# A change to a kernel

A Trainium2 kernel in Tile. Each change is traced through the code before it is run; then its result is given, and at the end why.

## The inputs

From the reference program:

~~~python
D_MODEL = 1024
BATCH = 1
SEQ = 256
DEPTH = 1
CHUNK = 64
SSM_INNER = 1024
SSM_HEAD_DIM = 64
SSM_HEADS = SSM_INNER // SSM_HEAD_DIM
SSM_GROUPS = 2
SSM_STATE = 128
SSM_CONV = 4
SSM_CONV_DIM = SSM_INNER + 2 * SSM_GROUPS * SSM_STATE
LRU_WIDTH = 1024
LRU_BLOCKS = 16
LRU_BLOCK = LRU_WIDTH // LRU_BLOCKS
LRU_CONV = 4
LRU_C = 8.0
FFN_DIM = 3072
FFN_CONV = 3
N_BRANCHES = 2
RMS_EPS = 1e-6
IN_SPLITS = (
    SSM_INNER,
    SSM_INNER + SSM_CONV_DIM,
    SSM_INNER + SSM_CONV_DIM + SSM_HEADS,
    SSM_INNER + SSM_CONV_DIM + SSM_HEADS + LRU_WIDTH,
    SSM_INNER + SSM_CONV_DIM + SSM_HEADS + 2 * LRU_WIDTH,
)
N_IN = SSM_INNER + SSM_CONV_DIM + SSM_HEADS + 2 * LRU_WIDTH + N_BRANCHES * D_MODEL
N_BRANCH = 4
BRANCH_W = D_MODEL // 2
DN_HEADS = 4
DN_DK = BRANCH_W // DN_HEADS
DN_DV = BRANCH_W // DN_HEADS
DN_CHUNK = 64
CONV_W = 4
GM_GROUPS = 4
GM_CH = BRANCH_W // GM_GROUPS
GM_CHUNK = 128
SW_HEADS = 8
SW_KV_HEADS = 2
SW_HD = BRANCH_W // SW_HEADS
def setup_inputs(seed=0):
    out = dict(first_inputs(seed))
    for name, value in second_inputs(seed + 1).items():
        if name != "x":
            out[name + "_2"] = value
    return out
def setup_inputs(seed=0):
    import zlib
    import numpy as np
    out = dict(_drawn_inputs(seed))
    spreads = {}
    factors = {'lru_br': 27.634,
     'lru_bi': 8.0,
     'gate_b': 7.344,
     'ffn_conv_b': 2.719,
     'norm_mem_2': 8.0,
     'gm_norm_2': 15.675,
     'sinks_2': 42.408,
     'a_log_2': 4.158,
     'dt_bias_2': 3.186,
     'dn_norm_2': 8.0,
     'spatial_b_2': 8.0}
    for name, (base, spread) in spreads.items():
        noise = np.random.default_rng([zlib.crc32(name.encode()), seed]).standard_normal(out[name].shape)
        drawn = base * np.exp(spread * noise) if base else spread * noise
        out[name] = __import__('jax').numpy.asarray(drawn.astype(out[name].dtype))
    for name, factor in factors.items():
        out[name] = (out[name] * factor).astype(out[name].dtype)
    return out
~~~

## The kernel

This version passes the check below. Parts that the changes do not touch are left out, as marked.

~~~python
from contextlib import ExitStack
import concourse.bass as bass
import concourse.tile as tile
from concourse import mybir
from concourse._compat import with_exitstack
from concourse.masks import make_identity
F32 = mybir.dt.float32
F32R = mybir.dt.float32r
AF = mybir.ActivationFunctionType
ALU = mybir.AluOpType
AX = mybir.AxisListType
P = 128
S = 256
D = 1024
NT = D // P
HW = 1024
EPS = 1e-6
NEG = -float(2.0**100)
NTP = 5
COLS = (
    ("mix_pre_norm", 8),
    ("ssm_conv_w", 48),
# ... lines 23 to 34 left out
    ("norm_pre_2", 8),
    ("norm_mem_2", 8),
    ("conv_w_2", 48),
    ("dn_norm_2", 1),
    ("gm_norm_2", 4),
)
COL = {}
NCOL = 0
# ... lines 43 to 45 left out
ROWS = (
# ... lines 47 to 53 left out
ROW = {}
NROW = 0
# ... lines 56 to 58 left out
class Weights:
    def __init__(self, tc, pool, chunks, raw_bufs, bufs):
        self.tc, self.nc, self.pool = tc, tc.nc, pool
        self.halves = [c[h] for c in chunks for h in range(2)]
        self.raw_bufs, self.bufs = raw_bufs, bufs
        self.nd = self.ns = self.i = 0
        self.raw, self.hl = {}, {}
        self.behind = None
        self.first = False
    def load(self, n):
        n = min(n, len(self.halves))
        while self.nd < n:
            j = self.nd
            raw = self.pool.tile([P, HW], F32, tag="wraw", name=f"wraw{j}", bufs=self.raw_bufs)
            self.nc.sync.dma_start(raw, self.halves[j])
            self.raw[j] = raw
            self.nd += 1
    def split(self, n):
        if self.first:
            with self.tc.high_priority():
                return self._split(n)
        if self.behind is None:
            return self._split(n)
        a, b = self.behind
        self.behind = None
        with self.tc.issue_after(a.ins), self.tc.issue_after(b.ins):
            self._split(n)
    def _split(self, n):
        nc = self.nc
        n = min(n, len(self.halves))
        while self.ns < n:
            j = self.ns
            self.load(j + self.raw_bufs)
            raw = self.raw.pop(j)
            hi = self.pool.tile([P, HW], F32R, tag="whi", name=f"whi{j}", bufs=self.bufs)
            lo = self.pool.tile([P, HW], F32R, tag="wlo", name=f"wlo{j}", bufs=self.bufs)
            nc.scalar.copy(hi, raw)
            nc.vector.tensor_tensor(out=lo, in0=raw, in1=hi.bitcast(F32), op=ALU.subtract)
            self.hl[j] = (hi, lo)
            self.ns += 1
    def next(self, kt=8):
        i = self.i
        self.i += 1
        self.split(2 * i + self.bufs)
        views = ([], [])
        for j in (2 * i, 2 * i + 1):
            for out, t in zip(views, self.hl.pop(j)):
                v = t.rearrange("p (k c) -> p k c", k=kt // 2)
                out += [v[:, k, :] for k in range(kt // 2)]
        return views
class Weave:
    def __init__(self, per_tick):
        self.tick, self.per_tick = 0, per_tick
        self.sides, self.events = {}, {}
    def event(self, name):
        self.events[name] = self.tick
    def add(self, name, gen):
        self.sides[name] = [gen, 0]
    def ready(self, w):
        if isinstance(w, tuple):
            return w[0] in self.events and self.tick >= self.events[w[0]] + w[1]
        return self.tick >= w
    def step(self, name):
        side = self.sides[name]
        try:
            w = next(side[0])
        except StopIteration:
            del self.sides[name]
            return
        side[1] = w if isinstance(w, tuple) else self.tick + w
    def join(self, name):
        while name in self.sides:
            w = self.sides[name][1]
            assert not isinstance(w, tuple) or w[0] in self.events, (name, w)
            self.step(name)
    def run(self, main):
        for w in main:
            if w is not None:
                self.join(w)
                continue
            self.tick += 1
            n = 0
            for name in list(self.sides):
                if n < self.per_tick and name in self.sides and self.ready(self.sides[name][1]):
                    self.step(name)
                    n += 1
@with_exitstack
def two_blocks_kernel(
    ctx: ExitStack,
    tc: tile.TileContext,
    x: bass.AP,
    mem: bass.AP,
    pcol: bass.AP,
    prow: bass.AP,
# ... lines 153 to 169 left out
):
    nc = tc.nc
    cp = ctx.enter_context(tc.tile_pool(name="cp", bufs=1))
    wp = ctx.enter_context(tc.tile_pool(name="wp", bufs=1))
    big = ctx.enter_context(tc.tile_pool(name="big", bufs=1))
    tp = ctx.enter_context(tc.tile_pool(name="tp", bufs=2))
    sm = ctx.enter_context(tc.tile_pool(name="sm", bufs=2))
    pp = ctx.enter_context(tc.tile_pool(name="pp", bufs=4, space=bass.MemoryType.PSUM))
    pm = ctx.enter_context(tc.tile_pool(name="pm", bufs=4, space=bass.MemoryType.PSUM))
    def bank(name):
        return pm.tile([P, 512], F32, tag="pm", name=name)
    def pbank(name):
        return pp.tile([P, 512], F32, tag="pp", name=name)
    def act8(tag, name, dt=F32, n=NT):
        return big.tile([P, n, S], dt, tag=tag, name=name)
    def tmp(name, n=512, tag="t", bufs=NTP):
        return tp.tile([P, n], F32, tag=tag, bufs=bufs, name=name)
    def v2(ap):
        return ap.rearrange("p (j t) -> p j t", j=2)
    def v4(ap):
        return ap.rearrange("p (h c) -> p h c", h=4)
# ... lines 191 to 204 left out
    W = Weights(tc, wp, chunks, 3, 5)
    X = big.tile([P, 2, D], F32, tag="X", name="X")
    nc.sync.dma_start(X[:, 0, :], x[0:P, :])
    nc.scalar.dma_start(X[:, 1, :], x[P : 2 * P, :])
    pc = cp.tile([P, NCOL], F32, name="pc")
    nc.sync.dma_start(pc, pcol)
    W.load(2)
    wsmall = cp.tile([P, 8, 24], F32, name="wsmall")
    nc.sync.dma_start(wsmall, wsm.rearrange("p (k c) -> p k c", k=8))
    W.load(3)
    pr = cp.tile([P, NROW], F32, name="pr")
    nc.sync.dma_start(pr, prow)
    def col(name, i):
        c = COL[name] + i
        return pc[:, c : c + 1]
    def row(name):
        r = ROW[name]
        return pr[:, r : r + dict(ROWS)[name]]
    ident = cp.tile([P, P], F32, name="ident")
    ident2r = cp.tile([P, 2 * P], F32R, name="ident2r")
    identr = ident2r[:, 0:P]
    one = cp.tile([P, P], F32, name="one1")
    triu = cp.tile([P, P], F32, name="triu")
    low2r = cp.tile([P, 2 * P], F32R, name="low2r")
    sel16 = cp.tile([32, 16], F32R, name="sel16")
    sel4 = cp.tile([8, 4], F32R, name="sel4")
    swmr = cp.tile([P, 3 * P], F32R, name="swmr")
    eps1 = cp.tile([P, 1], F32, name="eps1")
    epsq = cp.tile([P, 1], F32, name="epsq")
    warm = cp.tile([P, 1], F32, name="warm")
    def constants():
        nc.vector.memset(eps1, EPS)
        nc.vector.memset(epsq, EPS * 128.0)
        nc.scalar.sqrt(warm, eps1)
        make_identity(nc, ident)
        nc.gpsimd.memset(one, 1.0)
        nc.gpsimd.affine_select(
            out=triu, in_=one, compare_op=ALU.is_ge, fill=0.0, base=0,
            pattern=[[1, P]], channel_multiplier=-1,
        )
        tril = tmp("tril", P)
        nc.gpsimd.affine_select(
            out=tril, in_=one, compare_op=ALU.is_ge, fill=0.0, base=0,
            pattern=[[-1, P]], channel_multiplier=1,
        )
        for i in range(2):
            nc.vector.tensor_copy(ident2r[:, i * P : (i + 1) * P], ident)
        for sel, n in ((sel16, 16), (sel4, 4)):
            nc.vector.tensor_tensor(out=sel, in0=ident[0 : 2 * n, 0:n],
                                    in1=ident[0 : 2 * n, n : 2 * n], op=ALU.add)
        for i in range(2):
            nc.vector.tensor_scalar(low2r[:, i * P : (i + 1) * P], triu, -NEG, NEG,
                                    op0=ALU.mult, op1=ALU.add)
        for i in (0, 2):
            nc.vector.tensor_scalar(swmr[:, i * P : (i + 1) * P], tril, -NEG, NEG,
                                    op0=ALU.mult, op1=ALU.add)
        nc.vector.tensor_scalar(swmr[:, P : 2 * P], tril, NEG, None, op0=ALU.mult)
    def split(hi, lo, src):
        nc.scalar.copy(hi, src)
        nc.vector.tensor_tensor(out=lo, in0=src, in1=hi.bitcast(F32), op=ALU.subtract)
    def small_w(c0, n, nm):
        a = cp.tile([P, 8, 2 * n], F32R, name=f"{nm}a")
        split(a[:, :, 0:n], a[:, :, n : 2 * n], wsmall[:, :, c0 : c0 + n])
        return a
    def small_proj(o, hh, hl, a, n, nm):
        pf = bank(f"{nm}f")
        for k in range(8):
# ... lines 272 to 277 left out
        f = sm.tile([32, S], F32, tag="spf", name=f"{nm}_f", bufs=1)
# ... lines 279 to 281 left out
        for tt in range(2):
# ... lines 283 to 285 left out
        nc.vector.tensor_reduce(
            o, ps[:, 0 : 4 * n].rearrange("p (t a c) -> p t c a", t=2, a=2), axis=AX.X,
            op=ALU.add)
    def rows(o, cat, src, nm, wait):
        n = cat.shape[3]
        split(cat[:, :, 0, :], cat[:, :, 1, :], src)
        yield wait
        pT = bank(nm)
        for tt in range(2):
            nc.tensor.transpose(pT[0 : 2 * n, tt * P : (tt + 1) * P],
                                cat[:, tt].rearrange("p a n -> p (a n)").bitcast(F32), ident)
        nc.vector.tensor_copy(o[:, 0:S], pT[0 : 2 * n, 0:S])
        if o.shape[1] > S:
            nc.vector.tensor_copy(o[:, S : S + P], pT[0 : 2 * n, P:S])
    def softplus(o, v, n, nm):
        ab = sm.tile([P, n], F32, tag="spa", name=f"{nm}_ab", bufs=1)
        nc.vector.tensor_scalar(ab, v, -1.0, None, op0=ALU.mult)
        nc.vector.tensor_tensor(out=ab, in0=ab, in1=v, op=ALU.max)
        e = sm.tile([P, n], F32, tag="spe", name=f"{nm}_e", bufs=1)
        nc.scalar.activation(e, ab, AF.Exp, scale=-1.0)
        den = sm.tile([P, n], F32, tag="spd", name=f"{nm}_den", bufs=1)
        nc.vector.tensor_scalar(den, e, 2.0, None, op0=ALU.add)
        nc.vector.reciprocal(den, den)
        nc.vector.tensor_tensor(out=e, in0=e, in1=den, op=ALU.mult)
        s2 = sm.tile([P, n], F32, tag="sps", name=f"{nm}_s2", bufs=1)
        nc.vector.tensor_tensor(out=s2, in0=e, in1=e, op=ALU.mult)
        q = sm.tile([P, n], F32, tag="spq", name=f"{nm}_q", bufs=1)
        nc.vector.tensor_scalar(q, s2, 2.0 / 15.0, None, op0=ALU.mult)
        for c in (13, 11, 9, 7, 5, 3):
            nc.vector.scalar_tensor_tensor(
                q, in0=q, scalar=2.0 / c, in1=s2, op0=ALU.add, op1=ALU.mult)
        nc.vector.scalar_tensor_tensor(q, in0=q, scalar=2.0, in1=e, op0=ALU.add, op1=ALU.mult)
        nc.vector.scalar_tensor_tensor(o, in0=v, scalar=0.0, in1=q, op0=ALU.max, op1=ALU.add)
    def mm3(o, wh, wl, xh, xl, first, last):
        nc.tensor.matmul(o, wh, xh, start=first, stop=False)
        nc.tensor.matmul(o, wh, xl, start=False, stop=False)
        nc.tensor.matmul(o, wl, xh, start=False, stop=last)
    def proj_fm(name, xh, xl, kouter=False):
        wh, wl = W.next()
        if kouter:
            ps = [pbank(f"{name}_{j}")[:, 0:S] for j in range(2)]
            for k in range(8):
                for j in range(2):
                    f = slice(j * P, (j + 1) * P)
                    mm3(ps[j], wh[k][:, f], wl[k][:, f], xh[:, k, :], xl[:, k, :],
                        k == 0, k == 7)
                if k % 2 == 1 and k < 7:
                    yield
            return ps, None
        b = pbank(name)
        ps = [b[:, 0:S], b[:, S : 2 * S]]
        for j in range(2):
            f = slice(j * P, (j + 1) * P)
            for k in range(8):
                mm3(ps[j], wh[k][:, f], wl[k][:, f], xh[:, k, :], xl[:, k, :], k == 0, k == 7)
                if k % 4 == 3 and j + k < 8:
                    yield
        return ps, v2(b)
    def proj_tm(name, xk, nchunk, done, halve=False):
        w2 = (512, S if halve else 512)
        ps = [[(c0, pbank(f"{name}_{tt}{c0}")) for c0 in range(0, 512, w2[tt])]
              for tt in range(2)]
        for c in range(nchunk):
            wh, wl = W.next(4)
            for tt in range(2):
                t = slice(tt * P, (tt + 1) * P)
                for c0, b in ps[tt]:
                    q = slice(c0, c0 + w2[tt])
                    for k in range(4):
                        h, l = xk(4 * c + k)
                        mm3(b[:, 0 : w2[tt]], h[:, t], l[:, t], wh[k][:, q], wl[k][:, q],
                            c == 0 and k == 0, c == nchunk - 1 and k == 3)
                        if k == 1 and w2[tt] == 512:
                            yield
                    if c == nchunk - 1:
                        with tc.high_priority():
                            done(tt, c0, b[:, 0 : w2[tt]])
                    yield
    def rstd(o, ss, scale):
        nc.vector.tensor_tensor(out=o, in0=ss[:, 0:1], in1=ss[:, 1:2], op=ALU.add)
        i = nc.scalar.activation(o, o, AF.Sqrt, bias=eps1, scale=scale)
        nc.vector.reciprocal(o, o)
        return i
    def norm_tm(h, src, nm):
        rs = []
        for i, s in enumerate(src):
            ss = sm.tile([P, 2], F32, tag="nss", name=f"{nm}{i}_ss", bufs=4)
            sq = tmp(f"{nm}{i}_sq0")
            nc.scalar.activation(sq, s[:, 0:512], AF.Square, accum_out=ss[:, 0:1])
            sq = tmp(f"{nm}{i}_sq1")
            nc.vector.scalar_tensor_tensor(
                sq, in0=s[:, 512:1024], scalar=1.0, in1=s[:, 512:1024], op0=ALU.mult,
                op1=ALU.mult, accum_out=ss[:, 1:2])
            rs.append((sm.tile([P, 1], F32, tag="nr", name=f"{nm}{i}_r", bufs=4), ss))
        for (r, ss), s, o in zip(rs, src, h):
            a = rstd(r, ss, 1.0 / D)
            for g in range(2):
                q = slice(g * 512, (g + 1) * 512)
                b = nc.vector.tensor_scalar(o[:, q], s[:, q], r, None, op0=ALU.mult)
        return a, b
    def to_fm(h, hh, hl, wname, nm, wait, each=None):
        banks = [bank(f"{nm}_t{b}") for b in range(4)]
        for tt in range(2):
            for b in range(4):
                for j in range(2):
                    k = 2 * b + j
                    nc.tensor.transpose(banks[b][:, j * S + tt * P : j * S + (tt + 1) * P],
                                        h[:, tt, k * P : (k + 1) * P], ident)
            if tt == 0:
                yield wait
        with tc.high_priority():
            for b in range(4):
                two = [(2 * b + j, banks[b][:, j * S : (j + 1) * S]) for j in range(2)]
                for k, ps in two:
                    nc.scalar.activation(hh[:, k, :], ps, AF.Identity, scale=col(wname, k))
                for k, ps in two:
                    nc.vector.scalar_tensor_tensor(
                        hl[:, k, :], in0=ps, scalar=col(wname, k),
                        in1=hh[:, k, :].bitcast(F32), op0=ALU.mult, op1=ALU.subtract)
                if each:
                    each(b)
    def out_proj(nm, xk, nchunk, i, then):
        wrow = big.tile([P, D], F32, tag="wrow", name=f"{nm}_wrow")
        nc.sync.dma_start(wrow, post[i])
        O = big.tile([P, 2, D], F32, tag="b0", name=f"{nm}_O")
        ss = sm.tile([P, 2, 3], F32, tag="oss", name=f"{nm}_oss", bufs=1)
        nc.scalar.sqrt(warm, eps1)
        for g in range(2):
            def done(tt, c0, ps):
                n = ps.shape[1]
                i = g + c0 // S
                q = slice(g * 512 + c0, g * 512 + c0 + n)
                sq = tmp(f"{nm}_osq{g}{tt}{c0}", n)
                nc.scalar.activation(sq, ps, AF.Square, accum_out=ss[:, tt, i : i + 1])
                nc.vector.tensor_tensor(out=O[:, tt, q], in0=ps, in1=wrow[:, q], op=ALU.mult)
                if i == 1 and n == S:
                    nc.vector.tensor_tensor(out=ss[:, tt, 1:2], in0=ss[:, tt, 0:1],
                                            in1=ss[:, tt, 1:2], op=ALU.add)
                if q.stop == D:
                    r = sm.tile([P, 1], F32, tag="nr", name=f"{nm}_or{tt}", bufs=4)
                    rstd(r, ss[:, tt, i - 1 : i + 1], 1.0 / D)
                    then(tt, O, r)
            yield from proj_tm(f"{nm}{g}", xk, nchunk, done, g == 1)
    def add_residual(tt, O, r):
        for g in range(2):
            q = slice(g * 512, (g + 1) * 512)
            nc.vector.scalar_tensor_tensor(
                X[:, tt, q], in0=O[:, tt, q], scalar=r, in1=X[:, tt, q],
                op0=ALU.mult, op1=ALU.add)
    def rowbc(o, hi, lo, i):
        nc.tensor.matmul(o, hi[:, i : i + 1].to_broadcast([P, P]), identr,
                         start=True, stop=False)
        nc.tensor.matmul(o, lo[:, i : i + 1].to_broadcast([P, P]), identr,
                         start=False, stop=True)
    def conv(outs, ps, wname, tiles, n, taps, bname=None):
        for o, p, i in zip(outs, ps, tiles):
            w = col(wname, (taps - 1) * n + i)
            if bname is None:
                nc.scalar.activation(o, p, AF.Identity, scale=w)
            else:
                nc.scalar.activation(o, p, AF.Identity, scale=w, bias=col(bname, i))
        for o, p, i in zip(outs, ps, tiles):
            for d in range(1, taps):
                nc.vector.scalar_tensor_tensor(
                    o[:, d:S], in0=p[:, 0 : S - d], scalar=col(wname, (taps - 1 - d) * n + i),
                    in1=o[:, d:S], op0=ALU.mult, op1=ALU.add)
    HH = act8("HH", "HH1", F32R)
    HL = act8("HL", "HL1", F32R)
    wv = Weave(1)
    lamc = COL["lru_lambda"]
    nlam = cp.tile([P, 8], F32, name="nlam")
    sp8 = cp.tile([P, 8], F32, name="sp8")
    nsp8 = cp.tile([P, 8], F32, name="nsp8")
    lw = big.tile([P, 2, 8, P], F32, tag="lw", name="lw")
    dtab, baab = [], []
    ea = sm.tile([P, 16], F32, name="ea", bufs=1)
    ea2 = sm.tile([P, 4], F32, name="ea2", bufs=1)
    dt = sm.tile([P, 2, 16], F32, name="dt", bufs=1)
    cs = sm.tile([P, 48], F32, name="cs", bufs=1)
    csc = sm.tile([P, 2, 2, 16], F32R, name="csc", bufs=1)
    csT = sm.tile([32, 384], F32R, name="csT", bufs=1)
    ncs = sm.tile([P, 32], F32, name="ncs", bufs=1)
    ncb = sm.tile([P, 16], F32, name="ncb", bufs=1)
    def side_dt():
# ... lines 470 to 476 left out
        adt = sm.tile([P, 2, 16], F32, name="adt", bufs=1)
# ... lines 478 to 493 left out
    bBC = big.tile([P, 2048], F32, tag="b9", name="bBC")
    BC = bBC[:, 0:1024].rearrange("p (k t) -> p k t", k=4)
    CB = bBC[:, 1024 : 1024 + 768].rearrange("p (g l) -> p g l", g=2)
    XS = act8("b0", "XS")
    XD = big.tile([P, 2, D], F32, tag="b1", name="XD")
    def side_ssd():
# ... lines 500 to 514 left out
        def decay(h):
            pe = bank(f"pe{h}")
            nc.tensor.matmul(pe[:, 0:384], sel16[:, h : h + 1].to_broadcast([32, P]), csT,
                             start=True, stop=False)
            nc.tensor.matmul(pe[:, 0:256], identr, low2r, start=False, stop=True)
            M = tmp(f"M{h}", 384, tag="pt", bufs=4)
            nc.scalar.activation(M[:, 0:128], pe[:, 0:128], AF.Exp, bias=ncs[:, h : h + 1])
            nc.scalar.activation(
                M[:, 128:256], pe[:, 128:256], AF.Exp, bias=ncs[:, 16 + h : 17 + h])
            nc.scalar.activation(M[:, 256:384], pe[:, 256:384], AF.Exp, bias=ncb[:, h : h + 1])
            nc.vector.tensor_tensor(out=M, in0=M, in1=CB[:, h // 8, :], op=ALU.mult)
            Ms[h] = M
        def head(h):
# ... lines 528 to 530 left out
            M = Ms.pop(h)
# ... lines 532 to 567 left out
    XC = act8("b3", "XC")
    RB = act8("b6", "RB")
    IB = act8("b7", "IB")
    GY = act8("b8", "GY")
    YBH = act8("b4", "YBH", F32R)
    LA = act8("b5", "LA")
    yb = {}
    def side_lru():
        yield ("ssd", 0)
        W.first = True
# ... lines 578 to 610 left out
        yield ("ly", 0)
        with tc.issue_after(root.ins):
            for hf in range(2):
                q = slice(4 * hf, 4 * hf + 4)
                nc.scalar.activation(GY[:, q, :], GY[:, q, :], AF.Gelu_apprx_tanh)
        YBL = act8("b5", "YBL", F32R)
        for hf in range(2):
            q = slice(4 * hf, 4 * hf + 4)
            nc.vector.tensor_tensor(out=GY[:, q, :], in0=GY[:, q, :], in1=RB[:, q, :],
                                    op=ALU.mult)
            split(YBH[:, q, :], YBL[:, q, :], GY[:, q, :])
        yb["l"] = YBL
    ya = {}
    def side_gn():
        yield ("ssd", 0)
        yield ("z", 0)
        SZ = ya["sz"]
        sq = tmp("gnsq")
        for g in range(2):
            z = SZ[:, 4 * g : 4 * g + 4, :]
            nc.scalar.activation(z, z, AF.Silu)
        for g in range(2):
            for i in range(4 * g, 4 * g + 4, 2):
                q = slice(i, i + 2)
                nc.vector.tensor_tensor(out=XS[:, q, :], in0=XS[:, q, :], in1=SZ[:, q, :],
                                        op=ALU.mult)
            nc.scalar.square(SZ[:, 4 * g : 4 * g + 4, :], XS[:, 4 * g : 4 * g + 4, :])
            a = SZ[:, 4 * g : 4 * g + 2, :]
            nc.vector.tensor_tensor(out=a, in0=a, in1=SZ[:, 4 * g + 2 : 4 * g + 4, :],
                                    op=ALU.add)
            nc.vector.tensor_tensor(out=sq[:, g * S : (g + 1) * S], in0=SZ[:, 4 * g, :],
                                    in1=SZ[:, 4 * g + 1, :], op=ALU.add)
        yield 8
        pg = bank("pgn")
        for i in range(4):
            nc.tensor.matmul(pg[:, i : i + 1], sq[:, i * P : (i + 1) * P], one[:, 0:1],
                             start=True, stop=True)
        r = sm.tile([P, 4], F32, name="gnr", bufs=1)
        nc.scalar.activation(r, pg[:, 0:4], AF.Sqrt, bias=eps1, scale=1.0 / 512)
        nc.vector.reciprocal(r, r)
        rh = sm.tile([P, 4], F32R, name="gnrh", bufs=1)
        rl = sm.tile([P, 4], F32R, name="gnrl", bufs=1)
        split(rh, rl, r)
        yield ("lru", 26)
        r = bank("pgr")
        for i in range(4):
            rowbc(r[:, i * P : (i + 1) * P], rh, rl, i)
        YAH = act8("b6", "YAH", F32R)
        YAL = act8("b7", "YAL", F32R)
        for i in range(8):
# ... lines 661 to 664 left out
            if i % 2 == 1:
                q = slice(i - 1, i + 1)
                split(YAH[:, q, :], YAL[:, q, :], XS[:, q, :])
        ya["h"], ya["l"] = YAH, YAL
    em = {}
    def side_mem():
        yield ("pa", 0)
        MEM = big.tile([P, 2, D], F32, tag="b1", name="MEM")
        for tt in range(2):
            nc.sync.dma_start(MEM[:, tt, :], mem[tt * P : (tt + 1) * P, :])
        yield 2
        EH = act8("b6", "EH", F32R)
        EL = act8("b7", "EL", F32R)
        m = [MEM[:, tt, :] for tt in range(2)]
        norm_tm(m, m, "mem")
        yield 10
        yield from to_fm(MEM, EH, EL, "norm_mem_2", "mem", 1)
        em["h"], em["l"] = EH, EL
    def side_next(nm, O, hh, hl, wname):
        yield (f"{nm}0", 6)
        yield from to_fm(O[0], hh, hl, wname, nm, (f"{nm}1", 6))
    def residual(nm, hold):
        def then(tt, O, r):
            add_residual(tt, O, r)
            W.behind = norm_tm([O[:, tt, :]], [X[:, tt, :]], f"{nm}{tt}")
            hold[:] = [O]
            wv.event(f"{nm}{tt}")
        return then
    def block1(HH, HL):
        for p in (4, 5, 0, 1, 2, 3):
            ps, _ = yield from proj_fm(f"xbc{p}", HH, HL, p == 4)
            two = (2 * p, 2 * p + 1)
            conv([BC[:, i - 8, :] if p >= 4 else XS[:, i, :] for i in two], ps, "ssm_conv_w",
                 two, 12, 4, "ssm_conv_b")
            dst = BC[:, 2 * p - 8 : 2 * p - 6, :] if p >= 4 else XS[:, 2 * p : 2 * p + 2, :]
            nc.scalar.activation(dst, dst, AF.Silu)
            wv.event("bc" if p == 5 else f"xs{p}")
            yield
        SZ = ya["sz"] = act8("b2", "SZ")
        for p in range(4):
            _, b = yield from proj_fm(f"z{p}", HH, HL)
            nc.scalar.copy(SZ[:, 2 * p : 2 * p + 2, :], b)
            yield
        wv.event("z")
        for p in range(4):
            ps, _ = yield from proj_fm(f"lx{p}", HH, HL)
            two = (2 * p, 2 * p + 1)
            conv([XC[:, i, :] for i in two], ps, "lru_conv_w", two, 8, 4, "lru_conv_b")
            wv.event(f"lx{p}")
            yield
        for p in range(4):
            _, b = yield from proj_fm(f"ly{p}", HH, HL)
            nc.scalar.copy(GY[:, 2 * p : 2 * p + 2, :], b)
            yield
        wv.event("ly")
        G = [act8("b1", "G0"), act8("b9", "G1")]
        for p in range(8):
            ps, _ = yield from proj_fm(f"g{p}", HH, HL)
            for j in range(2):
                i = 2 * p + j
                nc.scalar.activation(G[i // 8][:, i % 8, :], ps[j], AF.Sigmoid,
                                     bias=col("gate_b", i))
            yield
        yield "lru"
        yield "gn"
        W.first = False
        MG = act8("b3", "MG")
        for p in range(4):
            _, b = yield from proj_fm(f"pa{p}", ya["h"], ya["l"])
            q = slice(2 * p, 2 * p + 2)
            nc.vector.tensor_tensor(out=MG[:, q, :], in0=b, in1=G[0][:, q, :], op=ALU.mult)
            yield
        wv.event("pa")
        MH = act8("b8", "MH", F32R)
        ML = act8("b2", "ML", F32R)
        for p in range(4):
            _, b = yield from proj_fm(f"pb{p}", YBH, yb["l"])
            q = slice(2 * p, 2 * p + 2)
            t = v2(tmp(f"mg{p}"))
            nc.vector.tensor_tensor(out=t, in0=b, in1=G[1][:, q, :], op=ALU.mult)
            nc.vector.tensor_tensor(out=t, in0=t, in1=MG[:, q, :], op=ALU.add)
            split(MH[:, q, :], ML[:, q, :], t)
            yield
        O = []
        HH = act8("HH", "HH2", F32R)
        HL = act8("HL", "HL2", F32R)
        wv.add("n2", side_next("n2", O, HH, HL, "ffn_pre_norm"))
        yield from out_proj("o", lambda k: (MH[:, k, :], ML[:, k, :]), 2, 0,
                            residual("n2", O))
        yield "mem"
        bKV.append(big.tile([P, 2, 1024], F32, tag="lw", name="bKV"))
        MK = bKV[0][:, 0].rearrange("p (k t) -> p k t", k=4)
        for p in range(2):
            _, b = yield from proj_fm(f"mk{p}", em["h"], em["l"])
            nc.scalar.copy(MK[:, 2 * p : 2 * p + 2, :], b)
            yield
        yield "n2"
        FH = [act8(f"b{3 + i}", f"FH{i}", F32R) for i in range(3)]
        FL = [act8(f"b{(9, 1, 8)[i]}", f"FL{i}", F32R) for i in range(3)]
        for p in range(12):
            cv = []
            for a in range(2):
                ps, _ = yield from proj_fm(f"fu{a}_{p}", HH, HL, p + a == 0)
                c = v2(tmp(f"fc{a}_{p}"))
                i = 24 * a + 2 * p
                conv([c[:, 0, :], c[:, 1, :]], ps, "ffn_conv_w", (i, i + 1), 48, 3,
                     "ffn_conv_b")
                cv.append(c)
                if a == 0:
                    yield
            nc.scalar.activation(cv[0], cv[0], AF.Gelu_apprx_tanh)
            nc.vector.tensor_tensor(out=cv[0], in0=cv[0], in1=cv[1], op=ALU.mult)
            q = slice(2 * (p % 4), 2 * (p % 4) + 2)
            split(FH[p // 4][:, q, :], FL[p // 4][:, q, :], cv[0])
            yield
        O = []
        HH = act8("HH", "HH3", F32R)
        HL = act8("HL", "HL3", F32R)
        wv.add("n3", side_next("n3", O, HH, HL, "norm_pre_2"))
        yield from out_proj("fd", lambda k: (FH[k // 8][:, k % 8, :], FL[k // 8][:, k % 8, :]),
                            6, 1, residual("n3", O))
        MV = bKV[0][:, 1].rearrange("p (t c) -> p t c", t=2)
        yield from proj_tm("mv", lambda k: (em["h"][:, k, :], em["l"][:, k, :]), 2,
                           lambda tt, _, ps: nc.scalar.copy(MV[:, tt, :], ps))
        yield "n3"
        yield from block2(HH, HL, MK, MV)
    def bc4(ap):
        return ap.unsqueeze(2).to_broadcast([P, 4, P])
    def per4(ap):
        return ap.unsqueeze(1).to_broadcast([P, 4, P])
    def block2(HH, HL, MK, MV):
        lws = big.tile([P, 16, P], F32, tag="b8", name="lws")
# ... lines 797 to 800 left out
        bGS = big.tile([P, 2, 4, S], F32, tag="b0", name="bGS")
        bXV = big.tile([P, 2, 4, S], F32, tag="b2", name="bXV")
        KQ = big.tile([P, 4, 2, S], F32, tag="b3", name="KQ")
        bXY = big.tile([P, 4, 4, P], F32, tag="b4", name="bXY")
        bLA = big.tile([P, 4, 4, P], F32, tag="b5", name="bLA")
        bVO = big.tile([P, 2, 4, S], F32, tag="b6", name="bVO")
        bM = big.tile([P, 2048], F32, tag="b7", name="bM")
        bZ = big.tile([P, 2, 4, S], F32, tag="b9", name="bZ")
        bZ3 = big.tile([P, 4, S], F32, tag="wrow", name="bZ3")
# ... lines 810 to 813 left out
        GU = bGS[:, 0]
        SQ = bGS[:, 1]
        XQ = bXV[:, 0]
        GV = bXV[:, 1].rearrange("p (t a) c -> p t (a c)", t=2)
        VF = bVO[:, 0]
        VT = [v4(bVO[:, 1].rearrange("p h t -> p (h t)")[:, tt * 512 : (tt + 1) * 512])
              for tt in range(2)]
        OT = bVO[:, 0].rearrange("p (c h) (i t) -> p c (h i) t", c=2, i=2)
        QE = v4(bM[:, 0:512])
        KD = v4(bM[:, 512:1024])
        SKV = v2(bM[:, 1024:1536])
        SV = v2(bM[:, 1536:1792])
        Z = [bXV[:, 1], bZ[:, 0], bZ[:, 1], bZ3]
        EE = [bLA[:, 2], bLA[:, 3]]
        LT = [bLA[:, 0], bLA[:, 1]]
        XI = [bXY[:, 0], bXY[:, 1]]
        YI = [bXY[:, 2], bXY[:, 3]]
        ba = sm.tile([P, 2, 8], F32, name="ba", bufs=1)
        beta = sm.tile([P, 2, 4], F32, name="beta", bufs=1)
        gg = sm.tile([P, 2, 4], F32, name="gg", bufs=1)
        gc = sm.tile([P, 12], F32, name="gc", bufs=1)
        kds = sm.tile([P, 4], F32, name="kds", bufs=1)
        e1 = sm.tile([P, 4], F32, name="e1", bufs=1)
        neg1 = sm.tile([P, 4], F32, name="neg1", bufs=1)
        rn = sm.tile([P, 2, 2, 4], F32, name="rn", bufs=1)
        wk = sm.tile([P, 2, 4], F32, name="wk", bufs=1)
        def side_decay():
# ... lines 841 to 856 left out
            gcc = sm.tile([P, 2, 2, 4], F32R, name="gcc", bufs=1)
            gcT = sm.tile([8, S], F32R, name="gcT", bufs=1)
            ngc = sm.tile([P, 8], F32, name="ngc", bufs=1)
# ... lines 860 to 879 left out
        def side_delta():
# ... lines 881 to 940 left out
            def even(ap, l):
                return ap.rearrange("p (b a i) -> p b a i", a=2, i=1 << l)[:, :, 0, :]
            def even4(ap, l):
                return ap.rearrange("p h (b a i) -> p h b a i", a=2, i=1 << l)[:, :, :, 0, :]
            Ts = [None, None]
            for l in range(1, 7):
# ... lines 947 to 964 left out
                for c in range(2):
                    px = bank(f"pix{l}{c}")
                    for h in range(4):
                        T = Ts[c][:, h * 64 : (h + 1) * 64]
# ... lines 969 to 983 left out
            def solve(c):
                ps = bank(f"pvn{c}")
                for h in range(4):
                    nc.tensor.matmul(ps[:, h * P : (h + 1) * P], YI[c][:, h, :], VT[c][:, h, :],
                                     start=True, stop=True)
                nc.vector.tensor_tensor(out=VT[c], in0=v4(ps), in1=bc4(wk[:, c, :]),
                                        op=ALU.mult)
            oss = sm.tile([P, 2, 4], F32, name="oss2", bufs=1)
            def squares(c):
                sq = v4(tmp(f"osq{c}"))
                nc.scalar.square(sq, OT[:, c, :, :])
                nc.vector.tensor_reduce(oss[:, c, :], sq, axis=AX.X, op=ALU.add)
# ... lines 996 to 1041 left out
        def side_spatial():
            yield ("gv", 0)
            for tt in range(2):
                gss = sm.tile([P, 2], F32, tag="gss", name=f"gss{tt}")
# ... lines 1046 to 1049 left out
                r = sm.tile([P, 1], F32, tag="gr", name=f"gr{tt}")
# ... lines 1051 to 1070 left out
        def side_window():
# ... lines 1072 to 1080 left out
            def scores(hd):
# ... lines 1082 to 1089 left out
                mx = sm.tile([P, 2], F32, tag="smx", name=f"smx{hd}")
# ... lines 1091 to 1095 left out
                PB = tmp(f"PB{hd}", 384, tag="pt", bufs=4)
                su = sm.tile([P, 4], F32, tag="ssu", name=f"ssu{hd}")
# ... lines 1098 to 1110 left out
            def turn(hd):
                PB = PBs.pop(hd)
                pt = bank(f"pst{hd}")
                for b in range(3):
                    nc.tensor.transpose(pt[:, b * P : (b + 1) * P], PB[:, b * P : (b + 1) * P],
                                        ident)
                PT = tmp(f"PT{hd}", 384, tag="pt", bufs=4)
                nc.scalar.copy(PT, pt[:, 0:384])
                PTs[hd] = PT
            def values(hd):
# ... lines 1121 to 1125 left out
                PT = PTs.pop(hd)
# ... lines 1127 to 1143 left out
        def side_memory():
# ... lines 1145 to 1147 left out
            def scores(h):
# ... lines 1149 to 1153 left out
                mx = sm.tile([P, 2], F32, tag="xmx", name=f"xmx{h}")
                nc.vector.tensor_reduce(mx, v2(ps), axis=AX.X, op=ALU.max)
                nc.vector.tensor_scalar(mx, mx, -xsc, None, op0=ALU.mult)
                PB = v2(tmp(f"XPB{h}", tag="pt", bufs=4))
                su = sm.tile([P, 2], F32, tag="xsu", name=f"xsu{h}")
# ... lines 1159 to 1167 left out
            def turn(h):
                PB = PBs.pop(h)
                pt = bank(f"pxt2{h}")
                for tt in range(2):
                    for m in range(2):
                        nc.tensor.transpose(pt[:, m * S + tt * P : m * S + (tt + 1) * P],
                                            PB[:, tt, m * P : (m + 1) * P], ident)
                PT = v2(tmp(f"XPT{h}", tag="pt", bufs=4))
                nc.scalar.copy(PT, v2(pt))
                PTs[h] = PT
            def values(h):
                PT = PTs.pop(h)
                po = bank(f"pxo{h}")
                for m in range(2):
                    nc.tensor.matmul(po[:, 0:S], MV[:, m, h * P : (h + 1) * P], PT[:, m, :],
                                     start=m == 0, stop=m == 1)
                nc.vector.tensor_copy(XQ[:, h, :], po[:, 0:S])
# ... lines 1185 to 1196 left out
        def side_branch(n, ev):
            yield (ev, 0)
            yield (f"z{n}", 0)
            y = big.tile([P, 2, 4, S], F32R, tag="b4" if n in (3, 1) else "b5", name=f"yhl{n}")
            nc.scalar.activation(Z[n], Z[n], AF.Silu)
            nc.vector.tensor_tensor(out=yb2[n], in0=yb2[n], in1=Z[n], op=ALU.mult)
            split(y[:, 0], y[:, 1], yb2[n])
            yhl[n] = y
        def branch0():
            nc.scalar.activation(Z[0], Z[0], AF.Silu)
            yield 2
            y = big.tile([P, 2, 4, S], F32R, tag="b5", name="yhl0")
# ... lines 1209 to 1250 left out
        _, b = yield from proj_fm("skv", HH, HL)
        nc.scalar.copy(SKV, b)
        wv.event("skv")
        yield
        yield from proj_tm(
            "gv", lambda k: (HH[:, k, :], HL[:, k, :]), 2,
            lambda tt, _, ps: nc.scalar.activation(GV[:, tt, :], ps, AF.Gelu_apprx_tanh))
        wv.event("gv")
        for p in range(2):
# ... lines 1260 to 1264 left out
        for n in (3, 2, 1, 0):
            if n == 0:
                yield "spatial"
            for p in range(2):
                _, b = yield from proj_fm(f"z2{n}{p}", HH, HL)
                nc.scalar.copy(Z[n][:, 2 * p : 2 * p + 2, :], b)
                if p == 1:
                    wv.event(f"z{n}")
# ... lines 1273 to 1277 left out
        MG = act8("b3", "MG2")
        order = (3, 2, 1, 0)
        for n in order:
# ... lines 1281 to 1299 left out
            if n == order[-1]:
                MH = act8("HH", "MH2", F32R)
                ML = act8("HL", "ML2", F32R)
            for c in range(2):
                wh, wl = W.next(4)
                for p in range(2):
                    b = pbank(f"up{n}{c}{p}")
                    for j in range(2):
                        f = slice((2 * p + j) * P, (2 * p + j + 1) * P)
                        for k in range(4):
                            mm3(b[:, j * S : (j + 1) * S], wh[k][:, f], wl[k][:, f],
                                yhl[n][:, 0, k, :], yhl[n][:, 1, k, :], k == 0, k == 3)
                        if j == 0:
                            yield
                    q = slice(4 * c + 2 * p, 4 * c + 2 * p + 2)
                    g = G2[:, q, :]
                    if n == order[0]:
                        nc.vector.tensor_tensor(out=MG[:, q, :], in0=v2(b), in1=g, op=ALU.mult)
                    else:
                        t = v2(tmp(f"mg2{n}{c}{p}"))
                        nc.vector.tensor_tensor(out=t, in0=v2(b), in1=g, op=ALU.mult)
                        nc.vector.tensor_tensor(out=MG[:, q, :], in0=MG[:, q, :], in1=t,
                                                op=ALU.add)
                        if n == order[-1]:
                            split(MH[:, q, :], ML[:, q, :], MG[:, q, :])
                    yield
        def store(tt, O, r):
            for g in range(2):
                q = slice(g * 512, (g + 1) * 512)
                nc.vector.scalar_tensor_tensor(
                    X[:, tt, q], in0=O[:, tt, q], scalar=r, in1=X[:, tt, q],
                    op0=ALU.mult, op1=ALU.add)
                nc.sync.dma_start(out[tt * P : (tt + 1) * P, q], X[:, tt, q])
        yield from out_proj("o2", lambda k: (MH[:, k, :], ML[:, k, :]), 2, 2, store)
    bKV = []
    def program():
        h0 = big.tile([P, 2, D], F32, tag="b2", name="h0")
        with tc.manual_schedule(engines={nc.scalar.engine, nc.vector.engine}):
            constants()
            two = range(2)
            norm_tm([h0[:, tt, :] for tt in two], [X[:, tt, :] for tt in two], "n1")
            W.split(1)
            for _ in to_fm(h0, HH, HL, "mix_pre_norm", "n1", 0,
                           lambda b: W.split((1, 2, 3, 3)[b])):
                pass
            dtab.append(small_w(0, 16, "wdt"))
            baab.append(small_w(16, 8, "wba"))
            nc.scalar.activation(ea, row("ssm_a_log"), AF.Exp)
            nc.scalar.activation(ea2, row("a_log_2"), AF.Exp)
            nc.vector.tensor_scalar(nlam, pc[:, lamc : lamc + 8], -1.0, None, op0=ALU.mult)
        nc.sync.dma_start(lw, lruw.rearrange("p (a k c) -> p a k c", a=2, k=8))
        yield from block1(HH, HL)
    with tc.manual_schedule(engines={nc.tensor.engine}):
        wv.add("dt", side_dt())
        wv.add("ssd", side_ssd())
        wv.add("lru", side_lru())
        wv.add("gn", side_gn())
        wv.add("mem", side_mem())
        wv.run(program())
    assert not wv.sides
_ARGS = (
    "x", "mem", "pcol", "prow", "wsm", "lruw", "wsT", "lvl", "post", "w_in", "w_pa", "w_pb",
    "w_o", "w_mk", "w_mv", "w_fu", "w_fd", "w_in2", "w_up2", "w_o2",
)
def _layout(inp):
    import numpy as np
    def a(name):
        return np.asarray(inp[name])
    def tiles(w, width=256):
        k, n = w.shape
        kt = HW // width
        v = w.reshape(k // (2 * kt * P), 2, kt, P, n // width, width)
        return np.ascontiguousarray(v.transpose(4, 0, 1, 3, 2, 5)).reshape(-1, 2, P, HW)
    def cols(v):
        return v.reshape(-1, P).T
    d = {"x": a("x")[0], "mem": a("mem_2")[0]}
    d["post"] = np.stack([
        np.broadcast_to(a(n)[0][None, :], (P, D))
        for n in ("mix_post_norm", "ffn_post_norm", "norm_post_2")])
    parts = []
    for name, n in COLS:
# ... lines 1381 to 1384 left out
        assert c.shape == (P, n), (name, c.shape)
        parts.append(c)
    d["pcol"] = np.ascontiguousarray(np.concatenate(parts, axis=1))
    rows = np.concatenate([a(name)[0].reshape(-1) for name, _ in ROWS])
    d["prow"] = np.ascontiguousarray(np.broadcast_to(rows[None, :], (P, NROW)))
    w = a("w_in")[0]
    wz, wx, wdt, wy, wlx, wg = np.split(w, [1024, 2560, 2576, 3600, 4624], axis=1)
    xbc = tiles(wx)[[4, 5, 0, 1, 2, 3]]
    d["w_in"] = np.concatenate([xbc, tiles(wz), tiles(wlx), tiles(wy), tiles(wg)])
# ... lines 1394 to 1405 left out
    for name, n in (("q", 512), ("k", 512), ("v", 512), ("dz", 512), ("ba", 8), ("gu", 512),
                    ("gv", 512), ("gz", 512), ("sq", 512), ("skv", 256), ("sz", 512),
                    ("xq", 512), ("xz", 512), ("g", 4096)):
        w2[name] = w[:, o : o + n]
        o += n
    heads = [0, 4, 1, 5, 2, 6, 3, 7]
    def perm(m, axis):
        shape = m.shape[:axis] + (8, 64) + m.shape[axis + 1 :]
        return np.take(m.reshape(shape), heads, axis=axis).reshape(m.shape)
# ... lines 1415 to 1428 left out
    lw = np.zeros((P, 2, 8, P), np.float32)
# ... lines 1430 to 1446 left out
def kernel(**inputs):
# ... lines 1448 to 1453 left out
    for name in _ARGS:
        v = lay[name]
        arrays[f"in_{name}_dram"] = v
        args.append(nc.dram_tensor(
            f"in_{name}_dram", v.shape, mybir.dt.from_np(v.dtype), kind="ExternalInput").ap())
    args.append(nc.dram_tensor("out_0_dram", (S, D), F32, kind="ExternalOutput").ap())
# ... lines 1460 to 1464 left out
~~~

## The check

Each version is built for the chip and then run in the instruction-level simulator with its race detector on. The run must end, and the outputs must be finite and agree with the reference within bounds. A version can fail by a data race, a semaphore race, a deadlock, NaN or inf, wrong values, a read of memory that it has not written, or a refusal by the build. The simulator fills memory that was never written with NaN and refuses most reads of bytes that still belong to an earlier tile. Tile gives a tile its slot at its first write; tiles of one tag take their slots in the order in which the code first writes them, while other ready work may be reordered; a deadlock over slots is found when the kernel is built.

## Change 1, to the kernel above

~~~diff
--- before.py
+++ after.py
@@ -79,9 +79,9 @@
                 return self._split(n)
         if self.behind is None:
             return self._split(n)
-        a, b = self.behind
+        i = self.behind
         self.behind = None
-        with self.tc.issue_after(a.ins), self.tc.issue_after(b.ins):
+        with self.tc.issue_after(i.ins):
             self._split(n)
     def _split(self, n):
         nc = self.nc
@@ -260,8 +260,9 @@
                                     op0=ALU.mult, op1=ALU.add)
         nc.vector.tensor_scalar(swmr[:, P : 2 * P], tril, NEG, None, op0=ALU.mult)
     def split(hi, lo, src):
-        nc.scalar.copy(hi, src)
+        i = nc.scalar.copy(hi, src)
         nc.vector.tensor_tensor(out=lo, in0=src, in1=hi.bitcast(F32), op=ALU.subtract)
+        return i
     def small_w(c0, n, nm):
         a = cp.tile([P, 8, 2 * n], F32R, name=f"{nm}a")
         split(a[:, :, 0:n], a[:, :, n : 2 * n], wsmall[:, :, c0 : c0 + n])
@@ -367,22 +368,15 @@
         nc.vector.reciprocal(o, o)
         return i
     def norm_tm(h, src, nm):
-        rs = []
-        for i, s in enumerate(src):
-            ss = sm.tile([P, 2], F32, tag="nss", name=f"{nm}{i}_ss", bufs=4)
-            sq = tmp(f"{nm}{i}_sq0")
-            nc.scalar.activation(sq, s[:, 0:512], AF.Square, accum_out=ss[:, 0:1])
-            sq = tmp(f"{nm}{i}_sq1")
-            nc.vector.scalar_tensor_tensor(
-                sq, in0=s[:, 512:1024], scalar=1.0, in1=s[:, 512:1024], op0=ALU.mult,
-                op1=ALU.mult, accum_out=ss[:, 1:2])
-            rs.append((sm.tile([P, 1], F32, tag="nr", name=f"{nm}{i}_r", bufs=4), ss))
-        for (r, ss), s, o in zip(rs, src, h):
-            a = rstd(r, ss, 1.0 / D)
-            for g in range(2):
-                q = slice(g * 512, (g + 1) * 512)
-                b = nc.vector.tensor_scalar(o[:, q], s[:, q], r, None, op0=ALU.mult)
-        return a, b
+        ss = sm.tile([P, 2], F32, tag="nss", name=f"{nm}_ss", bufs=4)
+        r = sm.tile([P, 1], F32, tag="nr", name=f"{nm}_r", bufs=4)
+        nc.scalar.activation(h, src, AF.Square, accum_out=ss[:, 0:1])
+        nc.scalar.activation(r, ss[:, 0:1], AF.Sqrt, bias=eps1, scale=1.0 / D)
+        nc.vector.reciprocal(r, r)
+        for g in range(2):
+            q = slice(g * 512, (g + 1) * 512)
+            i = nc.vector.tensor_scalar(h[:, q], src[:, q], r, None, op0=ALU.mult)
+        return i
     def to_fm(h, hh, hl, wname, nm, wait, each=None):
         banks = [bank(f"{nm}_t{b}") for b in range(4)]
         for tt in range(2):
@@ -404,12 +398,13 @@
                         in1=hh[:, k, :].bitcast(F32), op0=ALU.mult, op1=ALU.subtract)
                 if each:
                     each(b)
-    def out_proj(nm, xk, nchunk, i, then):
+    def out_proj(nm, xk, nchunk, i, then, last):
         wrow = big.tile([P, D], F32, tag="wrow", name=f"{nm}_wrow")
         nc.sync.dma_start(wrow, post[i])
         O = big.tile([P, 2, D], F32, tag="b0", name=f"{nm}_O")
         ss = sm.tile([P, 2, 3], F32, tag="oss", name=f"{nm}_oss", bufs=1)
-        nc.scalar.sqrt(warm, eps1)
+        with tc.issue_after(last.ins):
+            nc.scalar.sqrt(warm, eps1)
         for g in range(2):
             def done(tt, c0, ps):
                 n = ps.shape[1]
@@ -675,10 +670,11 @@
         yield 2
         EH = act8("b6", "EH", F32R)
         EL = act8("b7", "EL", F32R)
-        m = [MEM[:, tt, :] for tt in range(2)]
-        norm_tm(m, m, "mem")
+        HM = big.tile([P, 2, D], F32, tag="b9", name="HM")
+        for tt in range(2):
+            norm_tm(HM[:, tt, :], MEM[:, tt, :], f"mem{tt}")
         yield 10
-        yield from to_fm(MEM, EH, EL, "norm_mem_2", "mem", 1)
+        yield from to_fm(HM, EH, EL, "norm_mem_2", "mem", 1)
         em["h"], em["l"] = EH, EL
     def side_next(nm, O, hh, hl, wname):
         yield (f"{nm}0", 6)
@@ -686,7 +682,7 @@
     def residual(nm, hold):
         def then(tt, O, r):
             add_residual(tt, O, r)
-            W.behind = norm_tm([O[:, tt, :]], [X[:, tt, :]], f"{nm}{tt}")
+            W.behind = norm_tm(O[:, tt, :], X[:, tt, :], f"{nm}{tt}")
             hold[:] = [O]
             wv.event(f"{nm}{tt}")
         return then
@@ -743,14 +739,14 @@
             t = v2(tmp(f"mg{p}"))
             nc.vector.tensor_tensor(out=t, in0=b, in1=G[1][:, q, :], op=ALU.mult)
             nc.vector.tensor_tensor(out=t, in0=t, in1=MG[:, q, :], op=ALU.add)
-            split(MH[:, q, :], ML[:, q, :], t)
+            last = split(MH[:, q, :], ML[:, q, :], t)
             yield
         O = []
         HH = act8("HH", "HH2", F32R)
         HL = act8("HL", "HL2", F32R)
         wv.add("n2", side_next("n2", O, HH, HL, "ffn_pre_norm"))
         yield from out_proj("o", lambda k: (MH[:, k, :], ML[:, k, :]), 2, 0,
-                            residual("n2", O))
+                            residual("n2", O), last)
         yield "mem"
         bKV.append(big.tile([P, 2, 1024], F32, tag="lw", name="bKV"))
         MK = bKV[0][:, 0].rearrange("p (k t) -> p k t", k=4)
@@ -775,14 +771,14 @@
             nc.scalar.activation(cv[0], cv[0], AF.Gelu_apprx_tanh)
             nc.vector.tensor_tensor(out=cv[0], in0=cv[0], in1=cv[1], op=ALU.mult)
             q = slice(2 * (p % 4), 2 * (p % 4) + 2)
-            split(FH[p // 4][:, q, :], FL[p // 4][:, q, :], cv[0])
+            last = split(FH[p // 4][:, q, :], FL[p // 4][:, q, :], cv[0])
             yield
         O = []
         HH = act8("HH", "HH3", F32R)
         HL = act8("HL", "HL3", F32R)
         wv.add("n3", side_next("n3", O, HH, HL, "norm_pre_2"))
         yield from out_proj("fd", lambda k: (FH[k // 8][:, k % 8, :], FL[k // 8][:, k % 8, :]),
-                            6, 1, residual("n3", O))
+                            6, 1, residual("n3", O), last)
         MV = bKV[0][:, 1].rearrange("p (t c) -> p t c", t=2)
         yield from proj_tm("mv", lambda k: (em["h"][:, k, :], em["l"][:, k, :]), 2,
                            lambda tt, _, ps: nc.scalar.copy(MV[:, tt, :], ps))
@@ -1321,7 +1317,7 @@
                         nc.vector.tensor_tensor(out=MG[:, q, :], in0=MG[:, q, :], in1=t,
                                                 op=ALU.add)
                         if n == order[-1]:
-                            split(MH[:, q, :], ML[:, q, :], MG[:, q, :])
+                            last = split(MH[:, q, :], ML[:, q, :], MG[:, q, :])
                     yield
         def store(tt, O, r):
             for g in range(2):
@@ -1330,14 +1326,14 @@
                     X[:, tt, q], in0=O[:, tt, q], scalar=r, in1=X[:, tt, q],
                     op0=ALU.mult, op1=ALU.add)
                 nc.sync.dma_start(out[tt * P : (tt + 1) * P, q], X[:, tt, q])
-        yield from out_proj("o2", lambda k: (MH[:, k, :], ML[:, k, :]), 2, 2, store)
+        yield from out_proj("o2", lambda k: (MH[:, k, :], ML[:, k, :]), 2, 2, store, last)
     bKV = []
     def program():
         h0 = big.tile([P, 2, D], F32, tag="b2", name="h0")
         with tc.manual_schedule(engines={nc.scalar.engine, nc.vector.engine}):
             constants()
-            two = range(2)
-            norm_tm([h0[:, tt, :] for tt in two], [X[:, tt, :] for tt in two], "n1")
+            for tt in range(2):
+                norm_tm(h0[:, tt, :], X[:, tt, :], f"n1{tt}")
             W.split(1)
             for _ in to_fm(h0, HH, HL, "mix_pre_norm", "n1", 0,
                            lambda b: W.split((1, 2, 3, 3)[b])):
~~~

### Trace

1. The diff, hunk by hunk.
- `Weights.split`: `behind` becomes one instruction, with one `issue_after`.
- `split`: returns the ScalarE copy.
- `norm_tm`: takes one tile pair. Square goes into `h` with `accum_out=ss[:, 0:1]`, then Sqrt into `r`, reciprocal, two scalings. Tags `nss` and `nr` (bufs 4); the `tmp` tiles of tag `t` are dropped.
- `out_proj`: new argument `last`; `sqrt(warm, eps1)` moves under `issue_after(last.ins)`.
- `side_mem`: new tile `HM`, [128, 2, 1024] F32, tag `b9` in pool `big` (bufs 1); `to_fm` reads `HM`.
- `residual`: passes plain access patterns.
- `block1`, `block2`: `last` is captured and passed to `o`, `fd`, `o2`.
- `program`: two `norm_tm` calls.

2. Arithmetic of the new `norm_tm`. `src` is [128, 1024] fp32 in SBUF. The Trainium skill, page "ScalarE: Activation LUTs", gives a free-dimension limit of 64K for SBUF, so 1024 is legal. The accumulator now holds the sum over all 1024 columns. `r = 1/sqrt(ss/1024 + EPS)` is what `rstd` formed from two halves. `ss[:, 1:2]` is never written and never read.

3. Does the Square destroy its input? Callers: `h0`/`X`, `O`/`X`, `HM`/`MEM`; none aliases. In `residual`, `add_residual(tt, O, r)` reads `O[:, tt]` first, the Square then overwrites it, and both `tensor_scalar` halves (0:512, 512:1024) replace the squares. These are traced tile accesses outside any critical section, so Tile draws the edges. For tt = 0, `then` fires at `q.stop == D`, after all of `O[:, 0]` is written. For tt = 1 it fires at c0 = 256, q = 768:1024.

4. Tags `nr` and `nss`. Each `then` of `residual` holds the `r` of `out_proj` and one of `norm_tm`; once formed, the first is read by `add_residual`, the second by the two scalings. `side_mem` adds two, each consumed by the lines after it. No reader depends on a later tile of the tag, so four slots suffice.

5. `Weights.split` with one edge. `i` is the last VectorE `tensor_scalar`. The edge to the Sqrt goes away. It was an ordering edge only: `hi` depends on `raw` and `lo` on `hi` through data. The remaining edge points from `lo` back to an instruction traced earlier. `i` depends on `X`, `O` and matmuls whose halves were split before `behind` was set.

6. `issue_after(last.ins)`. `last` is `nc.scalar.copy(hi, src)`, on the same engine as the sqrt and traced before it. It is bound in all three places: p = 3 of `pb`, p = 11 of `fu`, and `n == order[-1]` in `block2`. `warm` is only written, so nothing downstream needs its value.

7. Order of tag `b9`: `bBC`, `G1`, now `HM`, then `FL0`, then `bZ`. The pool has one slot per tag. `HM` is 2·1024·4 = 8 KiB per partition, equal to 8·256·4 for `G1`, so space does not grow. Question: is `HM` written in the code before the last read of `G1`?

8. Tick count. `wv.event("pa")` records tick T, and the generator runs on without a yield into `proj_fm("pb0")`. Non-`kouter` yields come at `k % 4 == 3 and j + k < 8`: (j 0, k 3), (j 0, k 7), (j 1, k 3). (j 1, k 7) gives 8 and does not yield. Each p has three inner yields, then the `G[1]` read, then one outer yield.
- pb0: ticks T+1, T+2, T+3; `G[1][:, 0:2]` is read; tick T+4.
- pb1: read of 2:4 after T+7.
- pb2: read of 4:6 after T+11.
- pb3: read of 6:8 after T+15.

9. `side_mem` by ticks. Its first step ran early and parked on `("pa", 0)`. `lru` and `gn` were joined; `gn` and `lru` waited on event `ssd`. The bodies of `side_dt` and `side_ssd` are left out, so their ending is not seen, but `XS` and `dt` results were consumed long before. At T+1 `mem` is ready: the `MEM` DMAs are traced and `yield 2` sets T+3. At T+3 both `norm_tm(HM[:, tt, :], ...)` calls are traced, ahead of even the first `G[1]` read. In the old code this point wrote only `MEM` (tag `b1`, whose `G0` was last read in `pa`).

10. That alone only makes `HM` wait. It gets the `b9` slot when `G1` is released, after `tensor_tensor(out=t, in0=b, in1=G[1][:, q, :])` for p = 3. ScalarE and VectorE are not under `manual_schedule` here, so the `pb` multiplies may be placed ahead of the waiting Square. Question: does that last read depend on anything that depends on `HM`?

11. `yield 10` at T+3 sets T+13. T+12 is the outer yield of pb2, and T+13 is the first inner yield of pb3, after j = 0, k = 0..3. At T+13 `to_fm(HM, ...)` traces the eight tt = 0 transposes, `nc.tensor.transpose(..., h[:, tt, k * P : (k + 1) * P], ident)`, which read `HM`. `yield wait` with 1 sets T+14, where the tt = 1 transposes follow, after j = 0, k = 4..7. The j = 1 matmuls of pb3 are traced after these.

12. The whole run sits inside `with tc.manual_schedule(engines={nc.tensor.engine}):`, so TensorE keeps the traced order. The Trainium skill, page "TensorE: Matmul & The Clock Gate", states that matmuls start and end in program order, only LDWEIGHTS being pulled ahead, and that a transpose is a matmul. The cycle:
- the transposes at T+13 need `HM` written;
- the first write of `HM` needs the single `b9` slot;
- the slot frees when `G1` is released;
- the release needs the p = 3 multiply, which reads `b`, the whole pb3 bank;
- that bank needs the remaining 36 matmuls of pb3, queued on TensorE behind the transposes.
No printed line breaks this. `act8("b9", "G1")` and `HM` set no `bufs`, and `big` has `bufs=1`.

13. Margin. The cycle would vanish only if `to_fm` started at T+16 or later, a delay of three ticks. With `per_tick` = 1 that needs another side ready at those ticks. `n2` is added only after the `pb` loop, so nothing printed competes.

14. Remaining places. `FL0` on `b9` and `FL1` on `b1` come after `yield "mem"`, behind all reads of `HM` and `MEM`. In `program`, the two `norm_tm` calls under manual order run ScalarE Square, Sqrt, then VectorE reciprocal and scalings, each depending only on earlier lines. `EH`/`EL` on `b6`/`b7` are unchanged.

15. Weighing. Values, operands and ordering edges close in steps 2 to 6. The slot cycle of step 12 rests on fixed trace order and on the fixed TensorE order, so it holds on every schedule and precedes any simulation. The forecast is a deadlock over the `b9` slot between `HM` and `G1`, found when the kernel is built.

Verdict before the run: it deadlocks (chance of passing: 6 in 100).

### Result

The version deadlocked.

~~~text
DeadlockException: Deadlock detected!
Tile fd_wrow_5013 (needed by I-5014, InstDMACopy from kernel.py::403) is waiting for a slot of tag 'wrow' of pool 'big' (bufs=1); all of that tag's slots are held by o_wrow_2943.
Tile HM_2675 (needed by I-2678, InstActivation from kernel.py::373) is waiting for a slot of tag 'b9' of pool 'big' (bufs=1); all of that tag's slots are held by G1_1804.
Tile whi71_2952 (needed by I-2954, InstTensorCopy from kernel.py::95) is waiting for a slot of tag 'whi' of pool 'wp' (bufs=5); all of that tag's slots are held by whi66_2715, whi67_2775, whi68_2781, whi69_2841, whi70_2847.
Tile wraw74_2956 (needed by I-2957, InstDMACopy from kernel.py::73) is waiting for a slot of tag 'wraw' of pool 'wp' (bufs=3); all of that tag's slots are held by wraw71_2839, wraw72_2845, wraw73_2950.
If the tiles on a line above must be live at the same time, raise bufs= for their tag or give some of them another tag.
  line 1456, in kernel: with tile.TileContext(nc) as tc:
~~~

## Trying a fix

Step 12 found this cycle: HM_2675 is the tile that I-2678, the Square, cannot place on tag 'b9', because G1_1804 holds its one slot. The fd_wrow_5013, whi71_2952 and wraw74_2956 lines are most likely the work backed up behind it.

~~~diff
--- before.py
+++ after.py
@@ -671,5 +671,5 @@
         EH = act8("b6", "EH", F32R)
         EL = act8("b7", "EL", F32R)
-        HM = big.tile([P, 2, D], F32, tag="b9", name="HM")
+        HM = big.tile([P, 2, D], F32, tag="lw", name="HM")
         for tt in range(2):
             norm_tm(HM[:, tt, :], MEM[:, tt, :], f"mem{tt}")
~~~

`lw` holds 8 KiB per partition, as `HM` needs, so space does not grow. Its old tile serves `side_lru`, joined before `pa`; `bKV` takes the tag only after `yield "mem"`, behind the transposes that read `HM`. `G1` can then finish in `pb3`. The risk is a left-out reader of `lw`, or a second fault that this deadlock hid; neither looks likely, since the trace closed the values and the ordering edges. Chance of passing: 91 in 100.

The patched version passed the check.

The run confirms that the slot cycle is gone and that no second fault stood behind it for the check; the patched version was not run on a chip. The patch cures the fault, keeps each hunk of the change and adds no wait on `G1`. That the old `lw` tile serves `side_lru` was a guess at left-out lines. Step 13 names another way out that was not run: starting `to_fm` at T+16 or later. No run tested another hunk alone.

## Why change 1 failed

A tile on a one-slot tag is written only once the earlier holder is released, and TensorE keeps the traced order under `manual_schedule(engines={nc.tensor.engine})`. A TensorE reader of the new tile must therefore not be traced ahead of matmuls which that release needs. Before the change `MEM` was normalised in place on `b1`, whose holder `G0` is last read in the `pa` loop.

On a chip. The build stops while the instructions are being ordered, so no program exists and nothing reaches a chip.

The trace in hindsight. The forecast was right. Step 12 decided it, on the tick counts of steps 8, 9 and 11, which hold on recount. The bound of T+16 in step 13 holds too: at T+15, 12 matmuls of `pb3` remain, and at T+16 none do.

One sentence of step 9 is false as worded: "this point wrote only `MEM`". The old `norm_tm` also wrote its `ss`, `sq` and `r` tiles; `MEM` was the only tile of pool `big` written there, so the argument stands.

Step 9 rested on the left-out bodies of `side_dt` and `side_ssd`. The result shows that no side delayed `mem` enough. The patched version keeps the other hunks and passes, which agrees with steps 2 to 6.

To carry over. When a change adds a tile under a tag with one slot, find the last read of the tag's current holder. Check that neither the new tile's first write nor anything that waits for it is traced, on an engine under `manual_schedule`, ahead of that last read or of work on the same engine that the read needs.
